# A change to a kernel

A Trainium2 kernel in Tile. Each change is traced through the code before it is run; then its result is given, and at the end why.

## The inputs

From the reference program:

~~~python
D_MODEL = 2048
BATCH = 1
SEQ = 256
DEPTH = 1
N_META = 16
D_MIX = 2 * D_MODEL
D_CONV = D_MIX // 2
CONV_GROUPS = 16
SHORT_CONV_W = 3
D_SSM = D_MIX - D_CONV
SSM_HEAD_DIM = 64
SSM_HEADS = D_SSM // SSM_HEAD_DIM
SSM_GROUPS = 8
SSM_HEADS_PER_GROUP = SSM_HEADS // SSM_GROUPS
SSM_STATE = 128
SSM_CONV_W = 4
CHUNK = 128
SSD_FRONT_PAD = CHUNK - N_META
D_XBC = D_SSM + 2 * SSM_GROUPS * SSM_STATE
D_IN_PROJ = 3 * D_CONV + D_SSM + D_XBC + SSM_HEADS
D_FF = 4 * D_MODEL
EPS = 1e-6
DT_MIN = 1e-3
DT_MAX = 1e-1
kernel_name = "hymba_shortconv_ssd_hybrid_layer"
_first_inputs = setup_inputs
_narrow_inputs = setup_inputs
~~~

The reference program's inputs, by name, type and shape:

~~~text
x: float32 [1, 256, 2048]
meta_tokens: float32 [16, 2048]
w_in: float32 [1, 2048, 12320]
short_conv_w: float32 [1, 3, 2048]
conv_norm_g: float32 [1, 2048]
ssm_conv_w: float32 [1, 4, 4096]
ssm_conv_b: float32 [1, 4096]
dt_bias: float32 [1, 32]
a_log: float32 [1, 32]
d_skip: float32 [1, 32]
ssm_norm_g: float32 [1, 2048]
w_out: float32 [1, 4096, 2048]
pre_mix_g: float32 [1, 2048]
post_mix_g: float32 [1, 2048]
pre_mlp_g: float32 [1, 2048]
post_mlp_g: float32 [1, 2048]
w_ff1: float32 [1, 2048, 8192]
w_ff2: float32 [1, 8192, 2048]
~~~

## The kernel

This version passes the check below. Parts that the changes do not touch are left out, as marked.

~~~python
from contextlib import ExitStack
import numpy as np
import concourse.bass as bass
import concourse.tile as tile
from concourse import mybir
from concourse._compat import with_exitstack
F32 = mybir.dt.float32
F32R = mybir.dt.float32r
AF = mybir.ActivationFunctionType
ALU = mybir.AluOpType
AX = mybir.AxisListType
P = 128
D = 2048
SEQ = 256
META = 16
T = SEQ + META
KD = D // P
DFF = 4 * D
NFF = DFF // P
NCONV = 16
TCARGS = dict(schedule_with_timeline_sim=True)
NGRP = 8
EPS = 1e-6
O_B, O_C, O_V, O_Z, O_X = 0, 2048, 4096, 6144, 8192
O_SB, O_SC, O_DT = 10240, 11264, 12288
V_G0, V_GCN, V_GSN, V_SCW, V_CW, V_CB, V_DSK, V_DTB, V_AL = (
    0, 16, 32, 48, 96, 224, 256, 272, 273)
NV = 274
C_ID, C_MASK, C_REP, C_SEL, C_M4, C_HOT, C_NS = (
    0, 128, 256, 384, 392, 396, 402)
NCST = 786
def bc(ap, axis, shape):
    return ap.unsqueeze(axis).broadcast_to(shape)
@with_exitstack
def hymba_layer(ctx: ExitStack, tc: tile.TileContext, ht, x, meta, vec, cst, g1, g2, g3,
                w_in, w_out, w_ff1, w_ff2, out):
    nc = tc.nc
    PSUM = bass.MemoryType.PSUM
    mm = nc.tensor.matmul
    tr = nc.tensor.transpose
    stt = nc.vector.scalar_tensor_tensor
    ts = nc.vector.tensor_scalar
    mul = nc.vector.tensor_mul
    act = nc.scalar.activation
    const = ctx.enter_context(tc.tile_pool(name="const", bufs=1))
    ring = ctx.enter_context(tc.tile_pool(name="ring", bufs=3))
    yctx = ctx.enter_context(ExitStack())
    nrm = yctx.enter_context(tc.tile_pool(name="nrm", bufs=1, side="right"))
    pm = ctx.enter_context(tc.tile_pool(name="pm", bufs=4, space=PSUM))
    pa = ctx.enter_context(tc.tile_pool(name="pa", bufs=3, space=PSUM))
    pn = ctx.enter_context(tc.tile_pool(name="pn", bufs=1, space=PSUM))
    def banks(i):
        if i % 2 == 0:
            return [pm.tile([P, 512], F32, tag="mm", name="mm") for _ in range(4)]
        return ([pa.tile([P, 512], F32, tag="aux", name="mm") for _ in range(3)]
                + [pn.tile([P, 512], F32, tag="n", name="mm")])
    def auxbank():
        return pa.tile([P, 512], F32, tag="aux", name="aux")
    def rsqrt(r, v, t):
        act(t, v, AF.Sqrt)
        nc.vector.reciprocal(r, t)
        stt(t, r, -0.5, v, op0=ALU.mult, op1=ALU.mult)
        mul(t, t, r)
        stt(r, t, 1.5, r, op0=ALU.add, op1=ALU.mult)
    aux, clock = [], [0]
    def later(delay, fn):
        aux.append((clock[0] + delay, fn))
    def chain(steps):
        if steps:
            (delay, fn), rest = steps[0], steps[1:]
            def run():
                fn()
                chain(rest)
            later(delay, run)
    def pump():
        clock[0] += 1
        due = [a for a in aux if a[0] <= clock[0]]
        if due:
            first = min(due, key=lambda a: a[0])
            aux.remove(first)
            first[1]()
    def drain():
        while aux:
            pump()
    def kp(w, k0, nk, c0, n):
        return w[k0 * P:(k0 + nk) * P, c0:c0 + n].rearrange("(k p) n -> p k n", p=P)
    groups = []
# ... lines 88 to 90 left out
    pieces = []
# ... lines 92 to 99 left out
    k_out = [2 * (8 * half + 2 * q + i) for q in range(4) for half in range(2) for i in range(2)]
    k_ff = list(range(0, NFF, 2))
    base_out = len(pieces)
    pieces += [(2, [(0, 1024, kp(w_out, k, 2, 1024 * h, 1024))]) for h in range(2) for k in k_out]
    base_ff1 = len(pieces)
    pieces += [(4, [(0, 512, kp(w_ff1, 4 * j, 4, 512 * n, 512))]) for n in range(16) for j in range(4)]
    base_ff2 = len(pieces)
    pieces += [(2, [(0, 1024, kp(w_ff2, k, 2, 1024 * h, 1024))]) for h in range(2) for k in k_ff]
    parts = {}
    def fetch(i):
        nk = pieces[i][0]
        got = []
        for t, d, n in (("raw", F32, 3), ("wh", F32R, 3), ("wl", F32R, 2)):
            if i == base_ff1 - 1 and t != "raw":
                pool, n = last, 1
            elif t == "wl" and i >= base_out + 2 and i % 3 == (1 if i < base_ff1 else 2):
                pool, n = wl3, 1
            else:
                pool = ring
            tile_ = pool.tile([P, 2048], d, tag=t, name=t, bufs=n)
            got.append(tile_.rearrange("p (k n) -> p k n", k=nk))
        return got
    def rows_in(i, raw, ks):
        for lo, hi, src in pieces[i][1]:
            nc.sync.dma_start(raw[:, ks, lo:hi], src[:, ks])
    def halve(raw, wh, wl, ks):
        nc.scalar.copy(wh[:, ks], raw[:, ks])
        nc.vector.tensor_sub(wl[:, ks], raw[:, ks], wh[:, ks])
    def load(i):
        if i >= len(pieces) or i in parts:
            return
        nk = pieces[i][0]
        raw, wh, wl = fetch(i)
        rows_in(i, raw, slice(0, nk))
        step = 1 if base_ff1 < i < base_ff1 + 3 else nk // 2
        for k in range(0, nk, step):
            halve(raw, wh, wl, slice(k, k + step))
        parts[i] = (wh, wl)
    def piece(i):
        for d in range(3):
            load(i + d)
        return parts[i]
    vec_sb = const.tile([P, NV], F32, name="vec_sb")
    cst_sb = const.tile([P, NCST], F32, name="cst_sb")
    ident = cst_sb[:, C_ID:C_ID + P]
    ones = const.tile([P, P], F32, name="ones")
    nc.vector.memset(ones, 1.0)
    nsel = nrm.tile([P, 6, 64], F32R, name="nsel")
    hot = nrm.tile([P, 6, P], F32R, name="hot")
    rhl = nrm.tile([P, SEQ], F32R, name="rhl")
    def vcol(i):
        return vec_sb[:, i:i + 1]
    ybuf = yctx.enter_context(tc.tile_pool(name="ybuf", bufs=1, side="right"))
    yt = [ybuf.tile([P, 2, SEQ], F32, tag=f"y{i}", name=f"y{i}") for i in range(16)]
    def scratch(tag, dtype=F32):
        t = nrm.tile([P, 2, SEQ], dtype, tag=tag, name=tag)
        return t.rearrange("p a b -> p (a b)")
    quarters = {}
    def sumsq(q, y2, rows):
# ... lines 159 to 165 left out
        def products():
            if q not in quarters:
                quarters[q] = [pn.tile([P, 512], F32, tag="n", name="nps"), 0]
            ps, n = quarters[q]
            for t, row in enumerate(rows):
                for s_ in (sqh, sql):
                    mm(ps[:64, :SEQ], lhsT=nsel[:, row], rhs=s_[:, t * SEQ:(t + 1) * SEQ],
                       start=(n == 0), stop=(n == 11))
                    n += 1
            quarters[q][1] = n
            if n == 12:
                norm_rows(q)
                chain([(8 if i == 0 else 1, lambda i=i: norm_apply(q, i)) for i in range(4)])
        later(5, products)
    def norm_rows(q):
        ps = quarters[q][0]
        v = scratch("nv")[:64, :SEQ]
        rt = scratch("nr")[:64]
        r, t = rt[:, :SEQ], rt[:, SEQ:]
        ts(v, ps[:64, :SEQ], EPS, None, op0=ALU.add)
        rsqrt(r, v, t)
        nc.vector.tensor_copy(rhl[:64], r)
        nc.vector.tensor_sub(rhl[32:64], r[32:64], rhl[32:64])
    def norm_apply(q, i):
        rb = auxbank()
        if i < 2:
            y2, gcol, slots = yt[2 * q + i], V_GCN + 4 * q + 2 * i, (2 * i, 2 * i + 1)
        else:
            y2, gcol, slots = yt[8 + 2 * q + i - 2], V_GSN + 4 * q + 2 * (i - 2), (2 + i,)
        for n, slot in enumerate(slots):
            mm(rb[:, n * SEQ:(n + 1) * SEQ], lhsT=hot[:, slot], rhs=rhl, start=True, stop=True)
        for t in range(2):
            n = t if i < 2 else 0
            stt(y2[:, t], y2[:, t], vcol(gcol + t), rb[:, n * SEQ:(n + 1) * SEQ],
                op0=ALU.mult, op1=ALU.mult)
    with ExitStack() as p1:
        xp = p1.enter_context(tc.tile_pool(name="xp", bufs=1, side="right"))
        sp = p1.enter_context(tc.tile_pool(name="sp", bufs=1))
        XH = [xp.tile([P, T], F32R, name=f"XH{k}") for k in range(KD)]
        XL = [xp.tile([P, T], F32R, name=f"XL{k}") for k in range(KD)]
        R0 = xp.tile([P, T], F32, name="R0")
        R0sq = xp.tile([P, T], F32, name="R0sq")
        dtt = xp.tile([P, 4, 32], F32, name="dtt")
        hlx = xp.tile([P, 2, P], F32, name="hlx")
        ah = xp.tile([P, 2, 4, P], F32R, name="ah")
        ecs = xp.tile([P, 2, 32], F32, name="ecs")
        carry = xp.tile([P, 32], F32, name="carry")
        xs0 = sp.tile([P, 2, T], F32, tag="xs", name="hs0", bufs=2)
        hs = [xs0[:, 0], xs0[:, 1]] + [yt[k].rearrange("p a b -> p (a b)")[:, :T] for k in range(2, KD)]
        wdt = sp.tile([P, 2, 256], F32, tag="xd", name="wdt").rearrange("p a b -> p (a b)")
        warm = xp.tile([P, 1], F32, name="warm")
        act(warm, ones[:, 0:1], AF.Square)
        nc.sync.dma_start(vec_sb, vec)
        nc.gpsimd.dma_start(cst_sb, cst)
        nc.gpsimd.dma_start(wdt.rearrange("p (k n) -> p k n", k=KD), kp(w_in, 0, KD, O_DT, 32))
        rq = xp.tile([P, 3, 3], F32, name="rq")
        def split_input(k):
            if k % 4 == 0:
                first.append(fetch(k // 4))
                parts[k // 4] = first[-1][1:]
            one = slice(k % 4, k % 4 + 1)
            nc.sync.dma_start(hs[k], ht[k * P:(k + 1) * P, :])
            rows_in(k // 4, first[-1][0], one)
            halve(*first[-1], one)
            act(XH[k], hs[k], AF.Copy, scale=vcol(V_G0 + k))
            stt(XL[k], hs[k], vcol(V_G0 + k), XH[k].bitcast(F32), op0=ALU.mult, op1=ALU.subtract)
        first = []
        def norm_input(k):
            xg = sp.tile([P, T], F32, tag="acc", name="xg", bufs=3)
            stt(xg, hs[k], vcol(V_G0 + k), R0, op0=ALU.mult, op1=ALU.mult)
            nc.scalar.copy(XH[k], xg)
            nc.vector.tensor_sub(XL[k], xg, XH[k])
        def input_norms():
            v, r, t = rq[:, 0], rq[:, 1], rq[:, 2]
            nc.vector.memset(v, 0.0)
            for i, (src, n) in enumerate(((meta, META), (x[:P], P), (x[P:], P))):
                xn = ring.tile([P, 2048], F32, tag="raw", name="xn")[:n]
                nc.sync.dma_start(xn, src)
                act(xn, xn, AF.Square, accum_out=v[:n, i:i + 1])
            ts(v, v, 1.0 / D, EPS, op0=ALU.mult, op1=ALU.add)
            rsqrt(r, v, t)
            dg = sp.tile([P, T], F32, tag="th", name="dg", bufs=2)
            ps = auxbank()
            for i, (lo, n) in enumerate(((0, META), (META, P), (META + P, P))):
                ts(dg[:n, lo:lo + n], ident[:n, :n], r[:n, i:i + 1], None, op0=ALU.mult)
                mm(ps[:, lo:lo + n], lhsT=ones[:n], rhs=dg[:n, lo:lo + n], start=True, stop=True)
            nc.scalar.copy(R0, ps[:, :T])
            act(R0sq, R0, AF.Square)
        def small(tag, dtype=F32):
            if tag not in ("e", "d", "sts"):
                return scratch(tag, dtype)
            shape = [P, 2, 256] if tag == "sts" else [P, 4, P]
            t = sp.tile(shape, dtype, tag=tag, name="dt_" + tag, bufs=2 if tag == "d" else 1)
            return t.rearrange("p a b -> p (a b)")
        dts = {}
        def dt_proj():
# ... lines 262 to 276 left out
            dts["dv"] = dv
        def dt_softplus(step):
            if step == 0:
                dts.update(zip(("e", "s", "q", "p", "dt"),
                               (small(n)[:32, :T] for n in ("sq", "nv", "nr", "e", "d"))))
            v, e, s_, q_, p_, dt_ = (dts[n] for n in ("dv", "e", "s", "q", "p", "dt"))
            if step == 0:
                stt(e, v, -1.0, v, op0=ALU.mult, op1=ALU.max)
                act(e, e, AF.Exp, scale=-1.0)
                ts(q_, e, 2.0, None, op0=ALU.add)
                nc.vector.reciprocal(q_, q_)
            elif step == 1:
                mul(s_, e, q_)
                mul(q_, s_, s_)
                ts(p_, q_, 1.0 / 15.0, None, op0=ALU.mult)
            elif step < 5:
                for n in ((13, 11), (9, 7), (5, 3))[step - 2]:
                    stt(p_, p_, 1.0 / n, q_, op0=ALU.add, op1=ALU.mult)
            else:
                stt(p_, p_, 1.0, s_, op0=ALU.add, op1=ALU.mult)
                ts(v, v, 0.0, None, op0=ALU.max)
                stt(dt_, p_, 2.0, v, op0=ALU.mult, op1=ALU.add)
        def dt_decay():
# ... lines 300 to 304 left out
            an = sp.tile([32, 1], F32, tag="an", name="an")
# ... lines 306 to 314 left out
            dl = sp.tile([32, 32], F32, tag="dl", name="dl")
            act(an, acs[:32, META + P - 1:META + P], AF.Exp)
            ts(dl, ident[:32, :32], an, None, op0=ALU.mult)
            dts.update(acs=acs, dd=dd, dl=dl)
        def dt_flip():
            dt_, dd = dts["dt"], dts["dd"]
            tq = auxbank()
# ... lines 322 to 333 left out
            nc.scalar.copy(carry, tq[:, 192:224])
        def dt_stack():
            acs = dts["acs"]
            rep = auxbank()
# ... lines 338 to 344 left out
            for c in range(2):
# ... lines 346 to 351 left out
                for lo, hi in ((64, 96), (96, 128)):
                    nc.vector.tensor_copy(ah[lo:hi, c], bc(m4[lo:hi], 2, [32, 4, P]))
        def dt_consts():
            ts(vec_sb[:, V_CW:V_DSK], vec_sb[:, V_CW:V_DSK], 0.5, None, op0=ALU.mult)
            nc.vector.tensor_copy(nsel.rearrange("p i m -> p (i m)"), cst_sb[:, C_NS:C_NS + 384])
            for i in range(6):
                nc.vector.tensor_copy(hot[:, i], cst_sb[:, C_HOT + i:C_HOT + i + 1].broadcast_to([P, P]))
            nc.vector.memset(rhl.bitcast(F32), 0.0)
        pers = p1.enter_context(tc.tile_pool(name="pers", bufs=1))
        xem, bmt = [], []
        for i in range(2):
            a = pers.tile([P, 256], F32, name=f"xem{i}")
            b = pers.tile([P, P], F32, name=f"bmt{i}")
# ... lines 365 to 368 left out
        def conv4(ps, ft, width, off, dst):
            n = off + width
            raw = sp.tile([P, T], F32, tag="ev", name="ev", bufs=2)
            nc.scalar.copy(raw[:, :n], ps)
            acc = sp.tile([P, T], F32, tag="acc", name="acc", bufs=3)[:, :width]
            th = sp.tile([P, T], F32, tag="th", name="th", bufs=2)[:, :width]
# ... lines 375 to 383 left out
        def silu2(dst, z):
            th = sp.tile([P, T], F32, tag="th", name="th", bufs=2)
            act(th[:, :SEQ], z, AF.Tanh, scale=0.5)
            stt(dst, th[:, :SEQ], 1.0, z, op0=ALU.add, op1=ALU.mult)
        def first_gate(g, t):
            mul(sz[g][:, t], sz[g][:, t], R0[:, META:])
            silu2(sz[g][:, t], sz[g][:, t])
        def heads(ap):
            return ap.rearrange("p (h d) -> p h d", h=4)
        def ssd(g, xs, bf, cf):
            xe, bm = xem[g % 2], bmt[g % 2]
            sel = cst_sb[:, C_SEL + g:C_SEL + g + 1]
            xd = sp.tile([P, 2, 256], F32, tag="xd", name="xd")
            xe1 = sp.tile([P, 256], F32, tag="xe1", name="xe1")
            b1 = sp.tile([P, P], F32, tag="b1", name="b1")
            cb = sp.tile([P, 2, P], F32, tag="cb", name="cb")
            sts = sp.tile([P, 2, 256], F32, tag="sts", name="sts")
            yk = sp.tile([P, 2, 256], F32, tag="e", name="yk")
            ds = []
            got = {}
            def dts_of(i, n):
                return bc(dtt[:n, i, 4 * g:4 * g + 4], 2, [n, 4, 64])
            def flip_x():
                t1 = auxbank()
                for c in range(2):
                    for t in range(2):
                        tr(t1[:, (2 * c + t) * P:(2 * c + t + 1) * P],
                           xs[:, t, META + P * c:META + P * (c + 1)], ident)
                for c in range(2):
                    mul(heads(xd[:, c]), heads(t1[:, c * 256:(c + 1) * 256]), dts_of(c, P))
                mul(heads(xe1), heads(t1[:, 0:256]), dts_of(2, P))
            def flip_b():
                t2 = auxbank()
                for t in range(2):
                    tr(t2[:META, t * P:(t + 1) * P], xs[:, t, :META], ident)
                tr(t2[:META, 256:384], bf[:, :META], ident)
                tr(t2[:, 384:512], bf[:, META:META + P], ident)
                mul(heads(xe[:META]), heads(t2[:META, 0:256]), dts_of(3, META))
                nc.scalar.copy(bm[:META], t2[:META, 256:384])
                nc.scalar.copy(b1, t2[:, 384:512])
            def c_times_b():
                cbp = auxbank()
                for c in range(2):
                    mm(cbp[:, c * P:(c + 1) * P], lhsT=bf[:, META + P * c:META + P * (c + 1)],
                       rhs=cf[:, P * c:P * (c + 1)], start=True, stop=True)
                mul(cb, cbp[:, :256].rearrange("p (a b) -> p a b", a=2),
                    bc(cst_sb[:, C_MASK:C_MASK + P], 1, [P, 2, P]))
            def states():
                s_ = auxbank()
                mm(s_[:, 0:256], lhsT=bm, rhs=xe, start=True, stop=True)
                mm(s_[:, 256:512], lhsT=b1, rhs=xe1, start=True, stop=True)
                nc.scalar.copy(sts[:, 0], s_[:, 0:256])
                mul(heads(sts[:, 1]), heads(sts[:, 0]), bc(carry[:, 4 * g:4 * g + 4], 2, [P, 4, 64]))
                nc.vector.tensor_add(sts[:, 1], sts[:, 1], s_[:, 256:512])
            def within(c):
                def run():
                    lg = sp.tile([P, P], F32R, tag="lg", name="lg", bufs=2)
                    ts(lg, hlx[:, c], sel, None, op0=ALU.mult)
                    def products():
                        pd = auxbank()
                        mm(pd, lhsT=lg, rhs=ah[:, c].rearrange("p r l -> p (r l)"), start=True, stop=True)
                        d_ = sp.tile([P, 4, P], F32, tag="d", name="d_", bufs=2)
                        df = d_.rearrange("p r l -> p (r l)")
                        ts(df, pd, 0.0, None, op0=ALU.min)
                        act(df, df, AF.Exp)
                        ds.append(d_)
                        mul(d_, d_, bc(cb[:, c], 1, [P, 4, P]))
                    later(1, products)
                return run
            def from_start():
                po = auxbank()
                for c in range(2):
                    mm(po[:, 256 * c:256 * (c + 1)], lhsT=cf[:, P * c:P * (c + 1)], rhs=sts[:, c],
                       start=True, stop=True)
                for c in range(2):
                    mul(heads(yk[:, c]), heads(po[:, 256 * c:256 * (c + 1)]),
                        bc(ecs[:, c, 4 * g:4 * g + 4], 2, [P, 4, 64]))
            def outputs(c):
                if c == 0:
                    got["y"] = auxbank()
                for t in range(2):
                    for j in range(2):
                        r = 2 * t + j
                        mm(got["y"][64 * j:64 * (j + 1), t * 256 + c * P:t * 256 + (c + 1) * P],
                           lhsT=xd[:, c, r * 64:(r + 1) * 64], rhs=ds[c][:, r], start=True, stop=True)
            def flip_y():
                yo = auxbank()
                for c in range(2):
                    for t in range(2):
                        tr(yo[:, t * 256 + c * P:t * 256 + (c + 1) * P], yk[:, c, t * P:(t + 1) * P], ident)
                y2 = yt[8 + g]
                nc.vector.tensor_add(y2, y2, yo.rearrange("p (t l) -> p t l", t=2))
                stt(y2, sz.pop(g), 0.5, y2, op0=ALU.mult, op1=ALU.mult)
            def gate():
                y2 = yt[8 + g]
                for t in range(2):
                    stt(y2[:, t], xs[:, t, META:], vcol(V_DSK + 2 * g + t),
                        got["y"][:, t * SEQ:(t + 1) * SEQ], op0=ALU.mult, op1=ALU.add)
            def norm():
                sumsq(g // 2, yt[8 + g], (4 + g % 2,))
            chain([(5, flip_x), (1, flip_b), (1, c_times_b), (1, within(0)),
                   (1, states), (1, within(1)), (1, from_start), (1, lambda: outputs(0)), (1, lambda: outputs(1)),
                   (0, gate), (1, flip_y), (1, norm)])
        def product(o, wh, wl, k, f, kk, lo):
            fs = slice(f * P, (f + 1) * P)
            mm(o, lhsT=wh[:, k, fs], rhs=XH[kk][:, lo:], start=(kk == 0), stop=False)
            mm(o, lhsT=wh[:, k, fs], rhs=XL[kk][:, lo:], start=False, stop=False)
            mm(o, lhsT=wl[:, k, fs], rhs=XH[kk][:, lo:], start=False, stop=(kk == KD - 1))
        t_lo = {"z": META, "b": META, "c": META - 2, "v": META - 2}
        for gi, (kind, idx) in enumerate(groups):
            raw_x = gi < 4
            ps = banks(0)
            if kind == "s":
                xs = sp.tile([P, 2, T], F32, tag="xs", name="xs", bufs=2)
                bf = sp.tile([P, T], F32, tag="bf", name="bf", bufs=2)
                cf = sp.tile([P, SEQ], F32, tag="cf", name="cf", bufs=2)
            elif kind == "z":
                for g in (2 * idx, 2 * idx + 1):
                    sz[g] = sp.tile([P, 2, SEQ], F32, tag="sz", name="sz", bufs=2)
            elif kind == "c":
                cs_t = sp.tile([P, 4, SEQ + 2], F32, tag="cs", name="cs_t")
            for j in range(4):
                if gi == 0:
                    for k in range(4 * (j + (j > 0)), min(4 * j + 8, KD)):
                        split_input(k)
                if gi > 0 or j == 3:
                    for d in range(3):
                        load(4 * gi + j + d)
                if gi == 1 and j == 1:
                    input_norms()
                wh, wl = parts[4 * gi + j]
                if gi == 4:
                    for k in range(4 * j, 4 * j + 4):
                        norm_input(k)
                if gi == 0:
                    for k in range(4):
                        for f in range(4):
                            product(ps[f][:, :SEQ], wh, wl, k, f, 4 * j + k, META)
                for f in range(4):
                    if kind == "s":
                        lo = 0 if f < 3 else META - 4
                    else:
                        lo = t_lo[kind]
                    o = ps[f][:, :T - lo]
                    for k in range(4 if gi else 0):
                        product(o, wh, wl, k, f, 4 * j + k, lo)
                    if j < 3:
                        pump()
                        continue
                    if kind == "s":
                        if f < 2:
                            conv4(o, 2 * idx + f, T, 0, xs[:, f])
                        elif f == 2:
                            conv4(o, 16 + idx, T, 0, bf)
                        else:
                            conv4(o, 24 + idx, SEQ, 4, cf)
                    elif kind == "z":
# ... lines 541 to 549 left out
                    elif kind == "v":
                        ft = 4 * idx + f
                        q = sp.tile([P, T], F32, tag="ev", name="q", bufs=2)[:, :SEQ + 2]
# ... lines 553 to 557 left out
                    else:
                        yy = yt[2 * idx + f // 2][:, f % 2]
                        mul(yy, yy, o)
                        if raw_x:
                            mul(yy, yy, R0[:, META:])
                        if f % 2:
                            later(1, lambda q=idx, i=f // 2: sumsq(q, yt[2 * q + i], (2 * i, 2 * i + 1)))
                    pump()
            if gi == 1:
                steps = [(1, lambda g=g, t=t: first_gate(g, t)) for g in range(2) for t in range(2)]
                steps += [(1, dt_proj)] + [(2 if i < 2 else 1, lambda i=i: dt_softplus(i)) for i in range(6)]
                chain(steps + [(1, dt_decay), (6, dt_stack), (1, dt_flip), (1, dt_consts)])
            if kind == "s":
                ssd(idx, xs, bf, cf)
    jit = ctx.enter_context(tc.tile_pool(name="jit", bufs=3))
    wl3 = ctx.enter_context(tc.tile_pool(name="wl3", bufs=1))
    left = ctx.enter_context(tc.tile_pool(name="left", bufs=1))
    def tok_stationary(base, korder, src, parity, dst, gain, ssq, tail, done, between):
        npc = len(korder)
        split = {}
        def prep(i):
            if i <= 2 * npc:
                load(base + i)
            if i >= 2 * npc or i in split:
                return
            yh = jit.tile([P, 2, SEQ], F32R, tag="jh", name="jh")
            yl = jit.tile([P, 2, SEQ], F32R, tag="jl", name="jl")
            s = src[korder[i % npc] // 2]
            nc.scalar.copy(yh, s)
            nc.vector.tensor_sub(yl, s, yh)
            split[i] = (yh, yl)
        def products(o, h, i, blk, nb):
            ns, bs = slice(512 * nb, 512 * (nb + 1)), slice(blk * P, (blk + 1) * P)
            wh, wl = parts[base + npc * h + i]
            yh, yl = split[npc * h + i]
            for k in range(2):
                first, last = i == 0 and k == 0, i == npc - 1 and k == 1
                mm(o, lhsT=yh[:, k, bs], rhs=wh[:, k, ns], start=first, stop=False)
                mm(o, lhsT=yh[:, k, bs], rhs=wl[:, k, ns], start=False, stop=False)
                mm(o, lhsT=yl[:, k, bs], rhs=wh[:, k, ns], start=False, stop=last)
        def leave(o, h, blk, nb):
            ns = slice(1024 * h + 512 * nb, 1024 * h + 512 * (nb + 1))
            square_sum(o, ssq[:, blk, 2 * h + nb:2 * h + nb + 1])
            if h == 1 and nb == 1:
                mean_square(ssq[:, blk])
            mul(dst[:, blk, ns], o, gain[:, ns])
        for h in range(2):
            four = banks(parity + h)
            ps = [four[:2], four[2:]]
            n = npc - tail if h == 1 else npc - 1
            for i in range(n):
                for d in range(3):
                    prep(npc * h + i + d)
                for blk in range(2):
                    for nb in range(2):
                        products(ps[blk][nb], h, i, blk, nb)
                        pump()
            for i in range(n, npc + (h == 0)):
                prep(npc * h + i)
            prep(npc * (h + 1))
            for blk in range(2):
                for nb in range(2):
                    for i in range(n, npc):
                        products(ps[blk][nb], h, i, blk, nb)
                        pump()
                        if h == 1:
                            between(blk, nb, i - n)
                    leave(ps[blk][nb], h, blk, nb)
                if h == 1:
                    done(blk)
    def square_sum(ap, total):
        junk = left.tile([P, 512], F32, tag="junk", name="junk")
        act(junk, ap, AF.Square, accum_out=total)
    def mean_square(sums):
        nc.vector.reduce_sum(rv[:, 0:1], sums, axis=AX.X)
        ts(rv[:, 0:1], rv[:, 0:1], 1.0 / D, EPS, op0=ALU.mult, op1=ALU.add)
    def rstd(dst):
        rsqrt(dst, rv[:, 0:1], rv[:, 1:2])
    hres = left.tile([P, 2, D], F32, name="hres")
    ssq = left.tile([P, 3, 2, 4], F32, name="ssq")
    rr = left.tile([P, 3, 2], F32, name="rr")
    rv = left.tile([P, 2], F32, name="rv")
    R2 = left.tile([P, SEQ], F32, name="R2")
    dg2 = left.tile([P, 2, P], F32, name="dg2")
    xpool = ExitStack()
    xr = xpool.enter_context(tc.tile_pool(name="xr", bufs=1))
    xt = [xr.tile([P, D], F32, name=f"xt{blk}") for blk in range(2)]
    last = xpool.enter_context(tc.tile_pool(name="last", bufs=1))
    gains = xpool.enter_context(tc.tile_pool(name="gains", bufs=1))
    g1t = gains.tile([P, D], F32, name="g1t")
    g2t = gains.tile([P, D], F32, name="g2t")
    for t, src in ((g1t, g1), (g2t, g2)):
        nc.scalar.dma_start(t, src.partition_broadcast(P).rearrange("p a b -> p (a b)"))
    for blk in range(2):
        nc.scalar.dma_start(xt[blk], x[blk * P:(blk + 1) * P, :])
    flips = {}
    def residual(blk):
        r = rr[:, 0, blk:blk + 1]
        rstd(r)
        for c in range(4):
            ns = slice(512 * c, 512 * (c + 1))
            stt(hres[:, blk, ns], hres[:, blk, ns], r, xt[blk][:, ns], op0=ALU.mult, op1=ALU.add)
            mul(xt[blk][:, ns], hres[:, blk, ns], g2t[:, ns])
    def flip(blk, c):
        tp = flips[blk][c]
        for k in range(4):
            tr(tp[:, k * P:(k + 1) * P], xt[blk][:, (4 * c + k) * P:(4 * c + k + 1) * P], ident)
    def between(blk, nb, i):
        if blk == 1 and nb == 1 and i < 2:
            if not flips:
                flips[0] = banks(0)
            flip(0, i)
    tok_stationary(base_out, k_out, yt, 0, hres, g1t, ssq[:, 0], 3, residual, between)
    drain()
    flip(0, 2)
    flip(0, 3)
    flips[1] = banks(1)
    xpool.close()
    yctx.close()
    h2pool = ExitStack()
    h2p = h2pool.enter_context(tc.tile_pool(name="h2p", bufs=1, reuse_waits="tile"))
    hbp = ctx.enter_context(tc.tile_pool(name="hbp", bufs=1, side="right"))
    hb = [hbp.tile([P, 2, SEQ], F32, tag=f"h{i}", name=f"h{i}") for i in range(NFF // 2)]
    H2 = {c: [h2p.tile([P, 4, SEQ], F32R, tag=f"h2{a}{c}", name=f"h2{a}{c}") for a in "hl"]
          for c in (2, 3, 0, 1)}
    for c in range(4):
        with tc.high_priority(offset=400 if c == 0 else 0):
            flip(1, c)
            for blk in range(2):
                bs = slice(blk * P, (blk + 1) * P)
                tp = flips[blk][c].rearrange("p (k t) -> p k t", k=4)
                hi, lo = H2[c]
                end_act = nc.scalar.copy(hi[:, :, bs], tp)
                end_dve = nc.vector.tensor_sub(lo[:, :, bs], tp, hi[:, :, bs])
        if c == 0:
            first_dve, first_act = end_dve, end_act
    def second_norm():
        for blk in range(2):
            for nb in range(4):
                square_sum(hres[:, blk, 512 * nb:512 * (nb + 1)], ssq[:, 1, blk, nb:nb + 1])
            mean_square(ssq[:, 1, blk])
            rstd(rr[:, 1, blk:blk + 1])
            ts(dg2[:, blk], ident, rr[:, 1, blk:blk + 1], None, op0=ALU.mult)
        def spread():
            r2p = auxbank()
            for blk in range(2):
                mm(r2p[:, blk * P:(blk + 1) * P], lhsT=ones, rhs=dg2[:, blk], start=True, stop=True)
            nc.scalar.copy(R2, r2p[:, :SEQ])
        later(3, spread)
    tpool = h2pool.enter_context(tc.tile_pool(name="tpool", bufs=2))
    for n in range(16):
        ps = banks(n)
        for j in range(4):
            if n == 0 and j == 0:
                with tc.issue_after(first_dve.ins), tc.issue_after(first_act.ins):
                    piece(base_ff1)
            wh, wl = piece(base_ff1 + 4 * n + j)
            for f in range(4):
                fs = slice(f * P, (f + 1) * P)
                o = ps[f][:, :SEQ]
                for k in range(4):
                    kk = 4 * j + k
                    hh, hl = (t[:, k] for t in H2[j])
                    mm(o, lhsT=wh[:, k, fs], rhs=hh, start=(kk == 0), stop=False)
                    mm(o, lhsT=wh[:, k, fs], rhs=hl, start=False, stop=False)
                    mm(o, lhsT=wl[:, k, fs], rhs=hh, start=False, stop=(kk == KD - 1))
                pump()
                if j == 3:
                    ft = 4 * n + f
                    t_ = tpool.tile([P, SEQ], F32, tag="t", name="t_")
                    stt(t_, o, 0.0, R2, op0=ALU.max, op1=ALU.mult)
                    act(hb[ft // 2][:, ft % 2], t_, AF.Square)
            if n == 0 and j == 1:
                with tc.issue_after(end_act.ins):
                    second_norm()
    h2pool.close()
    fr = ctx.enter_context(tc.tile_pool(name="fr", bufs=1))
    fg = fr.tile([P, 2, D], F32, name="fg")
    g3t = fr.tile([P, D], F32, name="g3t")
    nc.scalar.dma_start(g3t, g3.partition_broadcast(P).rearrange("p a b -> p (a b)"))
    def result(blk):
        r = rr[:, 2, blk:blk + 1]
        rstd(r)
        for nb in range(4):
            ns = slice(512 * nb, 512 * (nb + 1))
            stt(fg[:, blk, ns], fg[:, blk, ns], r, hres[:, blk, ns], op0=ALU.mult, op1=ALU.add)
            nc.sync.dma_start(out[blk * P:(blk + 1) * P, ns], fg[:, blk, ns])
    tok_stationary(base_ff2, k_ff, hb, 0, fg, g3t, ssq[:, 2], 2, result, lambda *a: None)
def _constants():
    c = np.zeros((P, NCST), np.float32)
    p = np.arange(P)
    c[p, C_ID + p] = 1.0
    c[:, C_MASK:C_MASK + P] = np.where(p[None, :] >= p[:, None], 1.0, 0.0)
    c[p % 32, C_REP + p] = 1.0
    for g in range(NGRP):
        c[:, C_SEL + g] = (p % 32) // 4 == g
    for r in range(4):
        c[:, C_M4 + r] = (p % 32) % 4 == r
    for i in range(6):
        c[:, C_HOT + i] = (p % 32 == i) & (p < 64)
        for m in (i, 32 + i):
            c[:, C_NS + 64 * i + m] = 1.0 / 128 if i < 4 else 1.0 / 256
    return c
def kernel(**inputs):
    import concourse.bacc as bacc
    from concourse.bass_utils import run_bass_kernel_spmd
    a = {k: np.asarray(v) for k, v in inputs.items()}
    def cols(v):
        return np.asarray(v).reshape(-1, P).T
    vec = np.concatenate([
        cols(a["pre_mix_g"][0]), cols(a["conv_norm_g"][0]),
        cols(a["ssm_norm_g"][0]),
        *[cols(a["short_conv_w"][0, k]) for k in range(3)],
        *[cols(a["ssm_conv_w"][0, k]) for k in range(4)],
        cols(a["ssm_conv_b"][0]),
        cols(np.repeat(a["d_skip"][0], 64)),
        np.tile(a["dt_bias"][0], 4)[:, None], np.tile(a["a_log"][0], 4)[:, None],
    ], axis=1)
    arrays = {
        "ht": np.ascontiguousarray(np.concatenate([a["meta_tokens"], a["x"][0]], axis=0).T),
        "x": np.ascontiguousarray(a["x"][0]),
        "meta": np.ascontiguousarray(a["meta_tokens"]),
        "vec": np.ascontiguousarray(vec),
        "cst": _constants(),
        "g1": np.ascontiguousarray(a["post_mix_g"]),
        "g2": np.ascontiguousarray(a["pre_mlp_g"]),
        "g3": np.ascontiguousarray(a["post_mlp_g"]),
        "w_in": np.ascontiguousarray(a["w_in"][0]),
        "w_out": np.ascontiguousarray(a["w_out"][0]),
        "w_ff1": np.ascontiguousarray(a["w_ff1"][0]),
        "w_ff2": np.ascontiguousarray(a["w_ff2"][0]),
    }
    nc = bacc.Bacc("TRN2", target_bir_lowering=False, num_devices=1)
    args = [nc.dram_tensor(n, v.shape, F32, kind="ExternalInput").ap() for n, v in arrays.items()]
    args.append(nc.dram_tensor("out", (SEQ, D), F32, kind="ExternalOutput").ap())
    with tile.TileContext(nc, **TCARGS) as tc:
        hymba_layer(tc, *args)
    r = run_bass_kernel_spmd(nc, [arrays], core_ids=[0])
    return r.results[0]["out"].reshape(1, SEQ, D)
~~~

## The check

Each version is built for the chip and then run in the instruction-level simulator with its race detector on. The run must end, and the outputs must be finite and agree with the reference within bounds. A version can fail by a data race, a semaphore race, a deadlock, NaN or inf, wrong values, a read of memory that it has not written, or a refusal by the build. The simulator fills memory that was never written with NaN and refuses most reads of bytes that still belong to an earlier tile. Tile gives a tile its slot at its first write; tiles of one tag take their slots in the order in which the code first writes them, while other ready work may be reordered; a deadlock over slots is found when the kernel is built.

## Change 1, to the kernel above

~~~diff
--- before.py
+++ after.py
@@ -1,4 +1,4 @@
-from contextlib import ExitStack
+from contextlib import ExitStack, nullcontext
 import numpy as np
 import concourse.bass as bass
 import concourse.tile as tile
@@ -18,21 +18,23 @@
 DFF = 4 * D
 NFF = DFF // P
 NCONV = 16
+TAIL = 3
+FL = {(1,0,2):(0,1),(1,1,0):(2,3)}
 TCARGS = dict(schedule_with_timeline_sim=True)
 NGRP = 8
 EPS = 1e-6
 O_B, O_C, O_V, O_Z, O_X = 0, 2048, 4096, 6144, 8192
 O_SB, O_SC, O_DT = 10240, 11264, 12288
-V_G0, V_GCN, V_GSN, V_SCW, V_CW, V_CB, V_DSK, V_DTB, V_AL = (
-    0, 16, 32, 48, 96, 224, 256, 272, 273)
-NV = 274
+V_G0, V_GCN, V_GSN, V_SCW, V_CW, V_CB, V_DSK, V_DTB, V_AL, V_G2 = (
+    0, 16, 32, 48, 96, 224, 256, 272, 273, 274)
+NV = 290
 C_ID, C_MASK, C_REP, C_SEL, C_M4, C_HOT, C_NS = (
     0, 128, 256, 384, 392, 396, 402)
 NCST = 786
 def bc(ap, axis, shape):
     return ap.unsqueeze(axis).broadcast_to(shape)
 @with_exitstack
-def hymba_layer(ctx: ExitStack, tc: tile.TileContext, ht, x, meta, vec, cst, g1, g2, g3,
+def hymba_layer(ctx: ExitStack, tc: tile.TileContext, ht, x, meta, vec, cst, g1, g3,
                 w_in, w_out, w_ff1, w_ff2, out):
     nc = tc.nc
     PSUM = bass.MemoryType.PSUM
@@ -56,11 +58,15 @@
                 + [pn.tile([P, 512], F32, tag="n", name="mm")])
     def auxbank():
         return pa.tile([P, 512], F32, tag="aux", name="aux")
-    def rsqrt(r, v, t):
+    def rsqrt(r, v, t, u, meanwhile=None):
         act(t, v, AF.Sqrt)
+        if meanwhile:
+            meanwhile()
+        else:
+            ts(u, v, -0.5, None, op0=ALU.mult)
         nc.vector.reciprocal(r, t)
-        stt(t, r, -0.5, v, op0=ALU.mult, op1=ALU.mult)
-        mul(t, t, r)
+        mul(t, r, r)
+        mul(t, t, u)
         stt(r, t, 1.5, r, op0=ALU.add, op1=ALU.mult)
     aux, clock = [], [0]
     def later(delay, fn):
@@ -128,12 +134,16 @@
     def load(i):
         if i >= len(pieces) or i in parts:
             return
-        nk = pieces[i][0]
+        nk, ff1 = pieces[i][0], base_ff1 <= i < base_ff2
         raw, wh, wl = fetch(i)
         rows_in(i, raw, slice(0, nk))
-        step = 1 if base_ff1 < i < base_ff1 + 3 else nk // 2
-        for k in range(0, nk, step):
-            halve(raw, wh, wl, slice(k, k + step))
+        for k in range(0, nk, 1 if ff1 else nk // 2):
+            if ff1:
+                g = vcol(V_G2 + (i - base_ff1) % 4 * 4 + k)
+                act(wh[:, k], raw[:, k], AF.Copy, scale=g)
+                stt(wl[:, k], raw[:, k], g, wh[:, k].bitcast(F32), op0=ALU.mult, op1=ALU.subtract)
+            else:
+                halve(raw, wh, wl, slice(k, k + nk // 2))
         parts[i] = (wh, wl)
     def piece(i):
         for d in range(3):
@@ -183,7 +193,7 @@
         rt = scratch("nr")[:64]
         r, t = rt[:, :SEQ], rt[:, SEQ:]
         ts(v, ps[:64, :SEQ], EPS, None, op0=ALU.add)
-        rsqrt(r, v, t)
+        rsqrt(r, v, t, v)
         nc.vector.tensor_copy(rhl[:64], r)
         nc.vector.tensor_sub(rhl[32:64], r[32:64], rhl[32:64])
     def norm_apply(q, i):
@@ -215,9 +225,7 @@
         wdt = sp.tile([P, 2, 256], F32, tag="xd", name="wdt").rearrange("p a b -> p (a b)")
         warm = xp.tile([P, 1], F32, name="warm")
         act(warm, ones[:, 0:1], AF.Square)
-        nc.sync.dma_start(vec_sb, vec)
-        nc.gpsimd.dma_start(cst_sb, cst)
-        nc.gpsimd.dma_start(wdt.rearrange("p (k n) -> p k n", k=KD), kp(w_in, 0, KD, O_DT, 32))
+        nc.sync.dma_start(vec_sb[:, :V_GCN], vec[:, :V_GCN])
         rq = xp.tile([P, 3, 3], F32, name="rq")
         def split_input(k):
             if k % 4 == 0:
@@ -229,6 +237,9 @@
             halve(*first[-1], one)
             act(XH[k], hs[k], AF.Copy, scale=vcol(V_G0 + k))
             stt(XL[k], hs[k], vcol(V_G0 + k), XH[k].bitcast(F32), op0=ALU.mult, op1=ALU.subtract)
+            if k == 8:
+                nc.sync.dma_start(vec_sb[:, V_GCN:], vec[:, V_GCN:])
+                nc.sync.dma_start(cst_sb, cst)
         first = []
         def norm_input(k):
             xg = sp.tile([P, T], F32, tag="acc", name="xg", bufs=3)
@@ -243,7 +254,7 @@
                 nc.sync.dma_start(xn, src)
                 act(xn, xn, AF.Square, accum_out=v[:n, i:i + 1])
             ts(v, v, 1.0 / D, EPS, op0=ALU.mult, op1=ALU.add)
-            rsqrt(r, v, t)
+            rsqrt(r, v, t, v)
             dg = sp.tile([P, T], F32, tag="th", name="dg", bufs=2)
             ps = auxbank()
             for i, (lo, n) in enumerate(((0, META), (META, P), (META + P, P))):
@@ -511,11 +522,13 @@
                         load(4 * gi + j + d)
                 if gi == 1 and j == 1:
                     input_norms()
+                    nc.sync.dma_start(wdt.rearrange("p (k n) -> p k n", k=KD), kp(w_in, 0, KD, O_DT, 32))
                 wh, wl = parts[4 * gi + j]
                 if gi == 4:
                     for k in range(4 * j, 4 * j + 4):
                         norm_input(k)
-                if gi == 0:
+                fmajor = gi > 0 or j == 3
+                if not fmajor:
                     for k in range(4):
                         for f in range(4):
                             product(ps[f][:, :SEQ], wh, wl, k, f, 4 * j + k, META)
@@ -525,7 +538,7 @@
                     else:
                         lo = t_lo[kind]
                     o = ps[f][:, :T - lo]
-                    for k in range(4 if gi else 0):
+                    for k in range(4 if fmajor else 0):
                         product(o, wh, wl, k, f, 4 * j + k, lo)
                     if j < 3:
                         pump()
@@ -566,13 +579,13 @@
             if gi == 1:
                 steps = [(1, lambda g=g, t=t: first_gate(g, t)) for g in range(2) for t in range(2)]
                 steps += [(1, dt_proj)] + [(2 if i < 2 else 1, lambda i=i: dt_softplus(i)) for i in range(6)]
-                chain(steps + [(1, dt_decay), (6, dt_stack), (1, dt_flip), (1, dt_consts)])
+                chain([(1, dt_consts)] + steps + [(1, dt_decay), (20, dt_stack), (1, dt_flip)])
             if kind == "s":
                 ssd(idx, xs, bf, cf)
     jit = ctx.enter_context(tc.tile_pool(name="jit", bufs=3))
     wl3 = ctx.enter_context(tc.tile_pool(name="wl3", bufs=1))
     left = ctx.enter_context(tc.tile_pool(name="left", bufs=1))
-    def tok_stationary(base, korder, src, parity, dst, gain, ssq, tail, done, between):
+    def tok_stationary(base, korder, src, parity, dst, gain, ssq, r, tail, done, between, late=None):
         npc = len(korder)
         split = {}
         def prep(i):
@@ -596,11 +609,21 @@
                 mm(o, lhsT=yh[:, k, bs], rhs=wl[:, k, ns], start=False, stop=False)
                 mm(o, lhsT=yl[:, k, bs], rhs=wh[:, k, ns], start=False, stop=last)
         def leave(o, h, blk, nb):
-            ns = slice(1024 * h + 512 * nb, 1024 * h + 512 * (nb + 1))
-            square_sum(o, ssq[:, blk, 2 * h + nb:2 * h + nb + 1])
-            if h == 1 and nb == 1:
-                mean_square(ssq[:, blk])
-            mul(dst[:, blk, ns], o, gain[:, ns])
+            i = 2 * h + nb
+            ns = slice(512 * i, 512 * (i + 1))
+            square_sum(o, ssq[:, blk, i:i + 1])
+            v, u = rv[:, blk, 0:1], rv[:, blk, 2:3]
+            if i < 3:
+                mul(dst[:, blk, ns], o, gain[:, ns])
+            if i == 2:
+                mean_square(v, ssq[:, blk, :3])
+                ts(u, v, -0.5, None, op0=ALU.mult)
+            if i == 3:
+                stt(v, ssq[:, blk, 3:], 1.0 / D, v, op0=ALU.mult, op1=ALU.add)
+                stt(u, ssq[:, blk, 3:], -0.5 / D, u, op0=ALU.mult, op1=ALU.add)
+                def last_gain():
+                    mul(dst[:, blk, ns], o, gain[:, ns])
+                rstd(r[:, blk:blk + 1], blk, (lambda: late.append(last_gain)) if late == [blk] else last_gain)
         for h in range(2):
             four = banks(parity + h)
             ps = [four[:2], four[2:]]
@@ -615,28 +638,29 @@
             for i in range(n, npc + (h == 0)):
                 prep(npc * h + i)
             prep(npc * (h + 1))
+            behind = None
             for blk in range(2):
                 for nb in range(2):
                     for i in range(n, npc):
-                        products(ps[blk][nb], h, i, blk, nb)
+                        with tc.issue_after(behind.ins) if behind else nullcontext():
+                            products(ps[blk][nb], h, i, blk, nb)
                         pump()
-                        if h == 1:
-                            between(blk, nb, i - n)
+                        behind = between(blk, nb, i - n) if h == 1 else None
                     leave(ps[blk][nb], h, blk, nb)
                 if h == 1:
                     done(blk)
     def square_sum(ap, total):
         junk = left.tile([P, 512], F32, tag="junk", name="junk")
         act(junk, ap, AF.Square, accum_out=total)
-    def mean_square(sums):
-        nc.vector.reduce_sum(rv[:, 0:1], sums, axis=AX.X)
-        ts(rv[:, 0:1], rv[:, 0:1], 1.0 / D, EPS, op0=ALU.mult, op1=ALU.add)
-    def rstd(dst):
-        rsqrt(dst, rv[:, 0:1], rv[:, 1:2])
+    def mean_square(v, sums):
+        nc.vector.reduce_sum(v, sums, axis=AX.X)
+        ts(v, v, 1.0 / D, EPS, op0=ALU.mult, op1=ALU.add)
+    def rstd(dst, blk, meanwhile=None):
+        rsqrt(dst, *(rv[:, blk, i:i + 1] for i in range(3)), meanwhile)
     hres = left.tile([P, 2, D], F32, name="hres")
     ssq = left.tile([P, 3, 2, 4], F32, name="ssq")
     rr = left.tile([P, 3, 2], F32, name="rr")
-    rv = left.tile([P, 2], F32, name="rv")
+    rv = left.tile([P, 2, 3], F32, name="rv")
     R2 = left.tile([P, SEQ], F32, name="R2")
     dg2 = left.tile([P, 2, P], F32, name="dg2")
     xpool = ExitStack()
@@ -645,58 +669,65 @@
     last = xpool.enter_context(tc.tile_pool(name="last", bufs=1))
     gains = xpool.enter_context(tc.tile_pool(name="gains", bufs=1))
     g1t = gains.tile([P, D], F32, name="g1t")
-    g2t = gains.tile([P, D], F32, name="g2t")
-    for t, src in ((g1t, g1), (g2t, g2)):
-        nc.scalar.dma_start(t, src.partition_broadcast(P).rearrange("p a b -> p (a b)"))
+    nc.scalar.dma_start(g1t, g1.partition_broadcast(P).rearrange("p a b -> p (a b)"))
     for blk in range(2):
         nc.scalar.dma_start(xt[blk], x[blk * P:(blk + 1) * P, :])
-    flips = {}
-    def residual(blk):
+    flips, H2 = {}, {}
+    h2pool = ExitStack()
+    def residual(blk, cs=range(4)):
         r = rr[:, 0, blk:blk + 1]
-        rstd(r)
+        for c in cs:
+            step = P if (blk, c) == (1, 0) else 512
+            for lo in range(512 * c, 512 * (c + 1), step):
+                ns = slice(lo, lo + step)
+                end = stt(hres[:, blk, ns], hres[:, blk, ns], r, xt[blk][:, ns], op0=ALU.mult, op1=ALU.add)
+        return end
+    def flip(blk, c):
+        tp = flips[blk][c].rearrange("p (k t) -> p k t", k=4)
+        bs = slice(blk * P, (blk + 1) * P)
+        hi, lo = (H2[c][:, :, i, bs] for i in range(2))
+        for k in range(4):
+            flips["last"] = tr(tp[:, k], hres[:, blk, (4 * c + k) * P:(4 * c + k + 1) * P], ident)
+        step = 1 if (blk, c) == (1, 0) else 4
+        for k in range(0, 4, step):
+            ks = slice(k, k + step)
+            end_act = nc.scalar.copy(hi[:, ks], tp[:, ks])
+            end_dve = nc.vector.tensor_sub(lo[:, ks], tp[:, ks], hi[:, ks])
+        return end_act, end_dve
+    def open_h2():
+        yctx.close()
+        h2p = h2pool.enter_context(tc.tile_pool(name="h2p", bufs=1, side="right", reuse_waits="tile"))
         for c in range(4):
-            ns = slice(512 * c, 512 * (c + 1))
-            stt(hres[:, blk, ns], hres[:, blk, ns], r, xt[blk][:, ns], op0=ALU.mult, op1=ALU.add)
-            mul(xt[blk][:, ns], hres[:, blk, ns], g2t[:, ns])
-    def flip(blk, c):
-        tp = flips[blk][c]
-        for k in range(4):
-            tr(tp[:, k * P:(k + 1) * P], xt[blk][:, (4 * c + k) * P:(4 * c + k + 1) * P], ident)
+            H2[c] = h2p.tile([P, 4, 2, SEQ], F32R, tag=f"h2{c}", name=f"h2{c}")
+        flips[0] = banks(0)
     def between(blk, nb, i):
-        if blk == 1 and nb == 1 and i < 2:
+        for c in FL.get((blk, nb, i), ()):
             if not flips:
-                flips[0] = banks(0)
-            flip(0, i)
-    tok_stationary(base_out, k_out, yt, 0, hres, g1t, ssq[:, 0], 3, residual, between)
+                open_h2()
+            flip(0, c)
+        return flips.pop("last", None)
+    late = [1]
+    tok_stationary(base_out, k_out, yt, 0, hres, g1t, ssq[:, 0], rr[:, 0], TAIL,
+                   lambda blk: blk or residual(blk), between, late)
     drain()
-    flip(0, 2)
-    flip(0, 3)
     flips[1] = banks(1)
-    xpool.close()
-    yctx.close()
-    h2pool = ExitStack()
-    h2p = h2pool.enter_context(tc.tile_pool(name="h2p", bufs=1, reuse_waits="tile"))
-    hbp = ctx.enter_context(tc.tile_pool(name="hbp", bufs=1, side="right"))
-    hb = [hbp.tile([P, 2, SEQ], F32, tag=f"h{i}", name=f"h{i}") for i in range(NFF // 2)]
-    H2 = {c: [h2p.tile([P, 4, SEQ], F32R, tag=f"h2{a}{c}", name=f"h2{a}{c}") for a in "hl"]
-          for c in (2, 3, 0, 1)}
     for c in range(4):
-        with tc.high_priority(offset=400 if c == 0 else 0):
-            flip(1, c)
-            for blk in range(2):
-                bs = slice(blk * P, (blk + 1) * P)
-                tp = flips[blk][c].rearrange("p (k t) -> p k t", k=4)
-                hi, lo = H2[c]
-                end_act = nc.scalar.copy(hi[:, :, bs], tp)
-                end_dve = nc.vector.tensor_sub(lo[:, :, bs], tp, hi[:, :, bs])
+        if c == 3:
+            with tc.issue_after(first_dve.ins):
+                late[1]()
+        end = residual(1, (c,))
+        end_act, end_dve = flip(1, c)
         if c == 0:
             first_dve, first_act = end_dve, end_act
+    xpool.close()
+    hbp = ctx.enter_context(tc.tile_pool(name="hbp", bufs=1, reuse_waits="tile"))
+    hb = [hbp.tile([P, 2, SEQ], F32, tag=f"h{i}", name=f"h{i}") for i in range(NFF // 2)]
     def second_norm():
         for blk in range(2):
             for nb in range(4):
                 square_sum(hres[:, blk, 512 * nb:512 * (nb + 1)], ssq[:, 1, blk, nb:nb + 1])
-            mean_square(ssq[:, 1, blk])
-            rstd(rr[:, 1, blk:blk + 1])
+            mean_square(rv[:, blk, 0:1], ssq[:, 1, blk])
+            rstd(rr[:, 1, blk:blk + 1], blk)
             ts(dg2[:, blk], ident, rr[:, 1, blk:blk + 1], None, op0=ALU.mult)
         def spread():
             r2p = auxbank()
@@ -704,7 +735,7 @@
                 mm(r2p[:, blk * P:(blk + 1) * P], lhsT=ones, rhs=dg2[:, blk], start=True, stop=True)
             nc.scalar.copy(R2, r2p[:, :SEQ])
         later(3, spread)
-    tpool = h2pool.enter_context(tc.tile_pool(name="tpool", bufs=2))
+    tpool = ctx.enter_context(tc.tile_pool(name="tpool", bufs=2))
     for n in range(16):
         ps = banks(n)
         for j in range(4):
@@ -714,35 +745,35 @@
             wh, wl = piece(base_ff1 + 4 * n + j)
             for f in range(4):
                 fs = slice(f * P, (f + 1) * P)
-                o = ps[f][:, :SEQ]
+                o = ps[f]
                 for k in range(4):
                     kk = 4 * j + k
-                    hh, hl = (t[:, k] for t in H2[j])
-                    mm(o, lhsT=wh[:, k, fs], rhs=hh, start=(kk == 0), stop=False)
-                    mm(o, lhsT=wh[:, k, fs], rhs=hl, start=False, stop=False)
-                    mm(o, lhsT=wl[:, k, fs], rhs=hh, start=False, stop=(kk == KD - 1))
+                    both = H2[j][:, k].rearrange("p i t -> p (i t)")
+                    mm(o, lhsT=wh[:, k, fs], rhs=both, start=(kk == 0), stop=False)
+                    mm(o[:, :SEQ], lhsT=wl[:, k, fs], rhs=both[:, :SEQ], start=False, stop=(kk == KD - 1))
                 pump()
                 if j == 3:
                     ft = 4 * n + f
                     t_ = tpool.tile([P, SEQ], F32, tag="t", name="t_")
-                    stt(t_, o, 0.0, R2, op0=ALU.max, op1=ALU.mult)
+                    nc.scalar.copy(t_, o[:, SEQ:])
+                    nc.vector.tensor_add(t_, t_, o[:, :SEQ])
+                    stt(t_, t_, 0.0, R2, op0=ALU.max, op1=ALU.mult)
                     act(hb[ft // 2][:, ft % 2], t_, AF.Square)
             if n == 0 and j == 1:
                 with tc.issue_after(end_act.ins):
                     second_norm()
     h2pool.close()
-    fr = ctx.enter_context(tc.tile_pool(name="fr", bufs=1))
+    fr = ctx.enter_context(tc.tile_pool(name="fr", bufs=1, side="right"))
     fg = fr.tile([P, 2, D], F32, name="fg")
     g3t = fr.tile([P, D], F32, name="g3t")
     nc.scalar.dma_start(g3t, g3.partition_broadcast(P).rearrange("p a b -> p (a b)"))
     def result(blk):
         r = rr[:, 2, blk:blk + 1]
-        rstd(r)
         for nb in range(4):
             ns = slice(512 * nb, 512 * (nb + 1))
             stt(fg[:, blk, ns], fg[:, blk, ns], r, hres[:, blk, ns], op0=ALU.mult, op1=ALU.add)
             nc.sync.dma_start(out[blk * P:(blk + 1) * P, ns], fg[:, blk, ns])
-    tok_stationary(base_ff2, k_ff, hb, 0, fg, g3t, ssq[:, 2], 2, result, lambda *a: None)
+    tok_stationary(base_ff2, k_ff, hb, 0, fg, g3t, ssq[:, 2], rr[:, 2], 2, result, lambda *a: None)
 def _constants():
     c = np.zeros((P, NCST), np.float32)
     p = np.arange(P)
@@ -772,6 +803,7 @@
         cols(a["ssm_conv_b"][0]),
         cols(np.repeat(a["d_skip"][0], 64)),
         np.tile(a["dt_bias"][0], 4)[:, None], np.tile(a["a_log"][0], 4)[:, None],
+        cols(a["pre_mlp_g"][0]),
     ], axis=1)
     arrays = {
         "ht": np.ascontiguousarray(np.concatenate([a["meta_tokens"], a["x"][0]], axis=0).T),
@@ -780,7 +812,6 @@
         "vec": np.ascontiguousarray(vec),
         "cst": _constants(),
         "g1": np.ascontiguousarray(a["post_mix_g"]),
-        "g2": np.ascontiguousarray(a["pre_mlp_g"]),
         "g3": np.ascontiguousarray(a["post_mlp_g"]),
         "w_in": np.ascontiguousarray(a["w_in"][0]),
         "w_out": np.ascontiguousarray(a["w_out"][0]),
~~~

### Trace

1. Hunks in order.
   - Constants: `TAIL`, `FL`, `V_G2` = 274, `NV` = 290; argument g2 goes.
   - `rsqrt` gains `u` and `meanwhile`.
   - `load` scales ff1 rows by `vcol(V_G2 + ...)` into tags wh and wl.
   - DMAs of vec_sb, cst_sb and wdt (tag xd) move.
   - Group 0 goes f-major at j == 3.
   - `dt_consts` goes first; `dt_stack` delay 6 becomes 20.
   - `leave` splits the mean square over rv[P,2,3] and can defer the last gain.
   - Products follow the transposes through `issue_after`.
   - g2t goes; `flip` transposes hres; H2 becomes four [P,4,2,256] tiles on the right; hbp goes left, fr right, and tpool moves from h2pool to ctx.
   - ff1 uses 512-wide matmuls and adds two halves of a bank.
   - The host appends `cols(a["pre_mlp_g"][0])`.

2. `rsqrt` arithmetic: t = sqrt(v), u = -0.5v, r = 1/t, t = r·r·u, r = (t + 1.5)·r, which is the same Newton step. With `rsqrt(r, v, t, v)` the act reads v before `ts` overwrites it, and the tracked dependence orders them. Neither caller reads v afterwards.

3. Does `leave` form v and u fully? At i = 2, v = (s0+s1+s2)/D + EPS and u = -0.5v. At i = 3, v += s3/D and u += -0.5·s3/D. The call `rsqrt(dst, *(rv[:, blk, i:i + 1] ...), meanwhile)` fills v, t, u from columns 0, 1, 2. Columns 0 and 2 are both written by then. For blk 0, `late == [blk]` compares [1] with [0], so last_gain runs at once. For blk 1 it is appended and `late[1]` is the closure. For ff2, late is None and it runs at once. All cases close.

4. Does the deferred gain meet a reused bank? In h = 1, `banks(1)` gives aux, aux, aux, n, so blk 1, nb 1 sits in pn. `flips[1] = banks(1)` puts its n tile at index 3. At c == 3 the order is `late[1]()`, `residual(1, (3,))`, `flip(1, 3)`. The first write of the new n tile follows the last read of the old one. The columns 1536:2048 of hres get the gain before the residual. The added edge from first_dve points backwards, so there is no cycle, and g1t is still open because `xpool.close()` follows the loop.

5. Transposes inside the tail: n = 13, so i - n is 0, 1, 2. At (1,0,2) `open_h2` closes yctx, then c = 0, 1 run; at (1,1,0) c = 2, 3. hres blk 0 is complete, as `done(0)` came before. All yh/yl splits are traced before the blk loop, so no later read of yt exists. `banks(0)` names pm tiles whose h = 0 users have left. `flips.pop("last", None)` returns the transpose; the next products queue behind it on TensorE, and it depends only on the residual for blk 0. No wait circle forms.

6. Could a pending closure still touch nrm or yt after that close? The last callbacks in the queue follow the final `sumsq`: products after 5 pumps and norm_apply after 8, 1, 1, 1. That is about 16 pumps, and h = 0 alone gives over 60. The queue is empty well before.

7. ff1 gain: pieces run n then j, so `(i - base_ff1) % 4 * 4 + k` is 4j + k. Piece 0 gives 0..3, piece 5 gives 4..7, piece 63 gives 12..15, columns 274..289. These arrive with `vec_sb[:, V_GCN:]` at k == 8 in group 0. A positive R2 and a gain inside the weight leave relu and square unchanged. The ACT scale and the DVE scalar are [P,1] SBUF operands, which both engines take.

8. Wide matmul: H2[j][:, k] is [P,2,256], contiguous, 512 columns, one 2 KiB bank. kk = 0 starts the whole bank. Left half sums wh·hh + wl·hh, right half wh·hl. No matmul that writes the right half carries a stop; is that a fault? The Trainium skill's PSUM page says last_mm behaves as 0x0 and that a partial sum may be read when synchronised. The left half's matmul adds because bits are set. `tensor_add(t_, t_, o[:, :SEQ])` has one PSUM input, and it waits for the ACT copy through t_, so the two engines do not meet in the bank. Whether the builder objects to the missing stop is not shown.

9. R2 timing: second_norm comes after j = 1, spread is due 3 pumps later, inside j = 2 at f = 2. First use is j = 3. Closed.

10. Moved loads: the gain columns V_G0 arrive first; ident is first needed in `input_norms`, after k == 8. wdt is written at group 1, j = 1, and dt_proj runs after group 1. Group 0, j = 3, f-major keeps kk = 12..15 per bank, with stop at 15 before the epilogue reads it.

11. Chain clock, zero at the end of group 1: dt_consts 1, gates 2..5, dt_proj 6, softplus 8, 10, 11..14, dt_decay 15, dt_stack 35, dt_flip 36 or 37. `raw_x` and `norm_input` at group 4 put s groups at 4 or later, with ssd starting at 53 or later, so ah, dtt and carry are written. dt_consts scales V_CW columns once, before such a group, and does not touch V_SCW.

12. Does the longer delay hold acs or dd across a reuse of scratch? If group 3 holds the final conv product, sumsq runs near 30 and takes scratch tiles before dt_stack at 35. Softplus uses sq, nv, nr, all dead by then; the tags of acs and dd stand in left-out lines of dt_decay. norm_rows needs 12 products and comes far later, so nv and nr are safe; only sumsq's own tags could clash. This stays unresolved.

13. Space at ff1, in bytes: const 4864, ring 65536, jit 12288, wl3 8192, left 20640, hbp 65536, tpool 2048, h2p 32768; sum 211872. The limit is about 208 KiB, so about 1,000 remain. Later fr at 24576 replaces h2p at 32768. The output projection lost g2t. The p1 phase grows by about 64 bytes; its total cannot be formed.

14. Pool order: right holds yctx, then h2p, then fr; left closes gains, last and xr from the top before hbp opens. The stacks nest.

15. Forecast: no printed line shows a fault. The riskiest new access is the deferred read of the pn bank, closed by `late[1]()` standing before `flip(1, 3)`. The remaining doubts are the scratch lifetimes over the 20-pump delay and the right half without a stop. A pass is expected.

Verdict before the run: it passes the check (chance of passing: 77 in 100).

### Result

The version passed the check.

## Why change 1 passed

A near version read memory that it had not written, or went out of bounds:

~~~text
RuntimeError: Attempt to read data for sbuf tensor nsel_77 (id: 9) accessed memory that's uninitialized
~~~

From that version to this one:

~~~diff
--- before.py
+++ after.py
@@ -580,5 +580,5 @@
                 steps = [(1, lambda g=g, t=t: first_gate(g, t)) for g in range(2) for t in range(2)]
                 steps += [(1, dt_proj)] + [(2 if i < 2 else 1, lambda i=i: dt_softplus(i)) for i in range(6)]
-                chain(steps + [(1, dt_decay), (20, dt_stack), (1, dt_flip), (1, dt_consts)])
+                chain([(1, dt_consts)] + steps + [(1, dt_decay), (20, dt_stack), (1, dt_flip)])
             if kind == "s":
                 ssd(idx, xs, bf, cf)
~~~

The fragile place is the first read of `nsel`, in `mm(ps[:64, :SEQ], lhsT=nsel[:, row], ...)` inside `sumsq`. Its only printed write is in `dt_consts`. Both are callbacks released by `pump`, and the kernel emits them in that order, so a read emitted before the write has no producer to wait for.

The clock is zero when group 1 ends. If group 3 is the first group to take the `else` branch that queues `sumsq` (its line in `groups` is left out, so likely), `later(1, ...)` at clock 29 runs `sumsq` at 30. `later(5, products)` is then due at 35.

In the near version `dt_decay` runs at 14 and `dt_stack` at 34. `dt_flip` is due at 35, but `products` was queued earlier and wins the tie. `dt_flip` runs at 36, and `dt_consts` cannot run before 37. The matmul thus reads `nsel` unwritten, as the message says: "sbuf tensor nsel_77 ... uninitialized".

With delay 6 in the old kernel, `dt_consts` ran at 22, ahead of 35; that short delay protected it. Here `chain([(1, dt_consts)] + steps ...` writes `nsel`, `hot` and `rhl` at pump 1, so the 20-pump wait no longer delays them. The rule comes from the code and the message: the write must be emitted before its first reader.

The trace in hindsight. The forecast was right. Step 11 decided it by placing "dt_consts 1", but it checked only the V_CW scaling and the readers `ah`, `dtt` and `carry`. It never named `nsel`. Step 12 put `sumsq` near 30 without following its `products` to 35, so the real risk was closed only in part.



Steps 11 and 12 rest partly on the left-out group order, and step 12 also on the left-out scratch tags. The pass settles two doubts for the build and simulator: the scratch lifetimes over the 20-pump delay, and the right half of the bank without a stop. The run does not settle either for the chip; for the missing stop, the Trainium skill's PSUM page states that setting `last_mm` has no observable effect on hardware.

To carry over. When a delay in a chain of deferred callbacks grows, recount the pump at which each later step in that chain writes its tiles, and compare it with the first read by every independent callback, ties in the queue included.
